# A change to a kernel

A Trainium2 kernel in Tile for eight cores. Each change is traced through the code before it is run; then its result is given, and at the end why.

## The inputs

From the reference program:

~~~python
D_MODEL = 1024
BATCH = 1
SEQ = 1024
DEPTH = 1
CHUNK = 64
N_MEM = 256
RMS_EPS = 1e-6
ATT_HEADS = 16
ATT_KV_HEADS = 2
ATT_HEAD_DIM = 64
ATT_GROUP = ATT_HEADS // ATT_KV_HEADS
ATT_DIM = ATT_HEADS * ATT_HEAD_DIM
KV_DIM = ATT_KV_HEADS * ATT_HEAD_DIM
ATT_WINDOW = 128
WIN_CHUNKS = ATT_WINDOW // CHUNK
BAND = WIN_CHUNKS * CHUNK
NEG_INF = -1e30
RWKV_HEAD = 64
RWKV_HEADS = D_MODEL // RWKV_HEAD
RWKV_DIM = RWKV_HEADS * RWKV_HEAD
LORA_W = 64
LORA_A = 64
LORA_G = 128
RWKV_SHIFT_SIZES = (RWKV_DIM, RWKV_DIM, RWKV_DIM, LORA_W, LORA_A, LORA_G)
RWKV_SHIFT_DIM = 3 * RWKV_DIM + LORA_W + LORA_A + LORA_G
GN_EPS = 64e-5
IN_SIZES = (ATT_DIM, KV_DIM, KV_DIM, RWKV_SHIFT_DIM, D_MODEL, D_MODEL)
D_IN = ATT_DIM + 2 * KV_DIM + RWKV_SHIFT_DIM + 2 * D_MODEL
X_HEADS = 4
X_HEAD_DIM = D_MODEL // X_HEADS
D_FF = 2816
kernel_name = 'hybrid_swa_sinks_rwkv7_macaron_block'
~~~

The reference program's inputs, by name, type and shape, before any split over the cores:

~~~text
x: bfloat16 [1, 1024, 1024]
mem: bfloat16 [1, 256, 1024]
ffn1_norm: bfloat16 [1, 1024]
ffn1_w_gate: bfloat16 [1, 1024, 2816]
ffn1_w_up: bfloat16 [1, 1024, 2816]
ffn1_w_down: bfloat16 [1, 2816, 1024]
mix_norm: bfloat16 [1, 1024]
w_in: bfloat16 [1, 1024, 6656]
attn_sinks: bfloat16 [1, 16]
rwkv_mu: bfloat16 [1, 3328]
rwkv_w0: bfloat16 [1, 1024]
rwkv_w2: bfloat16 [1, 64, 1024]
rwkv_a0: bfloat16 [1, 1024]
rwkv_a2: bfloat16 [1, 64, 1024]
rwkv_g2: bfloat16 [1, 128, 1024]
rwkv_k_k: bfloat16 [1, 1024]
rwkv_k_a: bfloat16 [1, 1024]
rwkv_r_k: bfloat16 [1, 16, 64]
rwkv_ln_w: bfloat16 [1, 1024]
rwkv_ln_b: bfloat16 [1, 1024]
w_out: bfloat16 [1, 1024, 1024]
cross_norm: bfloat16 [1, 1024]
mem_norm: bfloat16 [1, 1024]
w_cq: bfloat16 [1, 1024, 1024]
w_ckv: bfloat16 [1, 1024, 2048]
w_co: bfloat16 [1, 1024, 1024]
ffn2_norm: bfloat16 [1, 1024]
ffn2_w_gate: bfloat16 [1, 1024, 2816]
ffn2_w_up: bfloat16 [1, 1024, 2816]
ffn2_w_down: bfloat16 [1, 2816, 1024]
final_norm: bfloat16 [1024]
~~~

## The kernel

This version passes the check below. Parts that the changes do not touch are left out, as marked.

~~~python
import numpy as np
import concourse.bass as bass
from concourse import mybir
from concourse.replica_groups import get_cc_xor_peer_info
BF = mybir.dt.bfloat16
F32 = mybir.dt.float32
F16 = mybir.dt.float16
AF = mybir.ActivationFunctionType
OP = mybir.AluOpType
AX = mybir.AxisListType
GROUPS = [list(range(8))]
KAPPA = float(np.exp(-0.5))
LEVELS = [1, 2, 4, 8, 16, 32]
def input_shard_spec():
    C = ("core_a", "core_b", "hbm")
    return {
        "ffn1_w_gate": (None, None, "hbm"),
        "ffn1_w_up": (None, None, "hbm"),
        "ffn1_w_down": (None, "hbm", None),
        "ffn2_w_gate": (None, None, "hbm"),
        "ffn2_w_up": (None, None, "hbm"),
        "ffn2_w_down": (None, "hbm", None),
# ... lines 23 to 34 left out
def _consts():
    r = np.arange(128)
    P, S = r // 64, r % 64
    ident = np.eye(128)
# ... lines 39 to 64 left out
    sel = np.zeros((8, 128, 192), np.float32)
    ali = np.zeros((8, 128, 256), np.float32)
    for c in range(8):
        kv = c // 4
# ... lines 69 to 80 left out
def kernel(tc, ins, outs):
# ... lines 82 to 84 left out
    pe, dv, act, pool, sp = nc.tensor, nc.vector, nc.scalar, nc.gpsimd, nc.sync
# ... lines 86 to 91 left out
    def mm(o, l, r, start=True, stop=True, chk=False):
        return pe.matmul(o, l, r, start=start, stop=stop, skip_group_check=chk)
    def after(a, b):
        tc.add_manual_dep(a.ins, b.ins.name, mybir.DependencyInfo(mybir.DependencyClass.NoSync, mybir.DependencyReason.DATA), reason="order")
    with tc.sbuf_pool(name="const", bufs=1) as cp, \
# ... lines 97 to 99 left out
        early = wff1.__enter__()
        x_bf = early.tile([128, 2, 1024], BF, name="x_bf")
        sp.dma_start(out=x_bf[:, 0, :], in_=ins["x"][0][bass.ds(pid * 128, 128), :])
        opid = nc.s_assert_within(pid * 128 + 128 - (pid & 1) * 256, 0, 896)
        sp.dma_start(out=x_bf[:, 1, :], in_=ins["x"][0][bass.ds(opid, 128), :])
        cst = cp.tile([128, carr.shape[1]], BF, name="cst")
        rows1 = cp.tile([8, 128], BF, name="rows1")
        sp.dma_start(out=rows1[:], in_=ins["ffn1_norm"][0].rearrange("(a b) -> a b", b=128))
        sp.dma_start(out=cst[:, 0:coff["gmask"][0]], in_=c_dram[:, 0:coff["gmask"][0]])
        def C(k):
            o, n = coff[k]
            return cst[:, o:o + n]
        ident = C("ident")
        id16_t = cp.tile([128, 128], F16, name="id16")
        dv.tensor_copy(id16_t[:], ident)
        id16 = id16_t[:]
        rows = cp.tile([42, 128], BF, name="rows")
        RI = {}
        PCS = {"ffn1_norm": cp.tile([128, 8], F32, name="pcol1")}
        pcol = cp.tile([128, 42], F32, name="pcol")
        ompc = cp.tile([128, 42], F32, name="ompc")
        hcol = cp.tile([128, 5], F32, name="hcol")
        nhalf = cp.tile([128, 8], F32, name="nhalf")
        pool.memset(nhalf[:], -0.5)
        def small_loads():
            n = 0
            mu = ins["rwkv_mu"]
            small.append(dict(out=cst[:, coff["gmask"][0]:], in_=c_dram[:, coff["gmask"][0]:]))
            for i, nm in enumerate(("mu_r", "mu_k", "mu_v")):
                small.append(dict(out=rows[n:n + 1, :], in_=mu[:, bass.ds(pid * 128 + i * 1024, 128)]))
                RI[nm] = n
                n += 1
            for nm in ("mix_norm", "cross_norm", "mem_norm", "ffn2_norm"):
                small.append(dict(out=rows[n:n + 8, :], in_=ins[nm][0].rearrange("(a b) -> a b", b=128)))
                RI[nm] = n
                n += 8
            small.append(dict(out=rows[n:n + 2, :], in_=mu[0, 3072:3328].rearrange("(a b) -> a b", b=128)))
            RI["mu_u"] = n
            n += 2
            for nm in ("rwkv_w0", "rwkv_a0", "rwkv_k_k", "rwkv_k_a"):
                small.append(dict(out=rows[n:n + 1, :], in_=ins[nm][:, :]))
                RI[nm] = n
                n += 1
            small.append(dict(out=rows[n:n + 1, :], in_=ins["rwkv_r_k"][0].rearrange("a b -> (a b)").unsqueeze(0)))
            RI["r_k"] = n
            n += 1
            assert n == 42
        def col(nm, i=0):
            return pcol[:, RI[nm] + i:RI[nm] + i + 1]
        def omc(nm, i=0):
            return ompc[:, RI[nm] + i:RI[nm] + i + 1]
        xf = wk.tile([128, 1024], F32, name="xf")
        CH = [(0, 256), (256, 256), (512, 256), (768, 256), (1024, 256), (1280, 128)]
        small = []
        def ffn_weights(nm, eng, wp, gate=None, pre_d=None):
            g, u, d = ins[nm + "_w_gate"][0], ins[nm + "_w_up"][0], ins[nm + "_w_down"][0]
            gt, ut, dt_ = [], [], []
            for i, (o, n_) in enumerate(CH):
                for w_, l_, t_ in ((g, gt, "g"), (u, ut, "u")):
                    a = wp.tile([128, 8, n_], BF, tag=f"{t_}{i}", name=f"{nm}{t_}{i}")
                    if gate is not None:
                        pool.tensor_copy(a[0:1, 0, 0:1], gate[0:1, 0, 0:1])
                    eng.dma_start(out=a[:], in_=w_[:, o:o + n_].rearrange("(kt p) f -> p kt f", p=128))
                    if small and i > 0:
                        eng.dma_start(**small.pop(0))
                    l_.append(a)
            if pre_d is not None:
                pre_d()
            for i, (o, n_) in enumerate(CH):
                a = wp.tile([128, n_ // 128, 1024], BF, tag=f"d{i}", name=f"{nm}d{i}")
                if gate is not None:
                    pool.tensor_copy(a[0:1, 0, 0:1], gate[0:1, 0, 0:1])
                eng.dma_start(out=a[:], in_=d[o:o + n_, :].rearrange("(f p) d -> p f d", p=128))
                if small:
                    eng.dma_start(**small.pop(0))
                if small:
                    eng.dma_start(**small.pop(0))
                dt_.append(a)
            return gt, ut, dt_
        last_pow = [None]
        def rstd_of(src, tagp, wk):
            junk = wk.tile([128, 1024], BF, tag="junk", bufs=1, name="junk" + tagp)
            ss = wk.tile([128, 2], F32, tag="ss", bufs=2, name="ss" + tagp)
            for q in range(2):
                act.activation(junk[:, 512 * q:512 * q + 512], src[:, 512 * q:512 * q + 512], AF.Square, scale=1.0 / 32, accum_out=ss[:, q:q + 1])
            r = wk.tile([128, 1], F32, tag="rs", bufs=2, name="rs" + tagp)
            pool.tensor_scalar(ss[:, 0:1], ss[:, 0:1], ss[:, 1:2], 1e-6, OP.add, OP.add)
            last_pow[0] = pool.tensor_tensor(r[:], ss[:, 0:1], nhalf[:, 0:1], OP.pow)
            return r
        def norm_T(src, gain, dst, tagp, ps, wk):
            r = rstd_of(src, tagp, wk)
            h = wk.tile([128, 1024], F16, tag="hrow", bufs=2, name="h" + tagp)
            gc = PCS[gain][:] if gain in PCS else pcol[:, RI[gain]:RI[gain] + 8]
            for q in range(2):
                dv.tensor_scalar(h[:, 512 * q:512 * q + 512], src[:, 512 * q:512 * q + 512], r[:], None, OP.mult)
            for q in range(2):
                pt = ps.tile([128, 4, 128], F16, tag="ps", name=f"pt{q}" + tagp)
                for k in range(4):
                    pe.transpose(pt[:, k, :], h[:, 512 * q + 128 * k:512 * q + 128 * k + 128], id16)
                if q == 0:
                    dv.tensor_tensor(dst[:, 0:4, :], pt[:], gc[:, 0:4].unsqueeze(2).to_broadcast([128, 4, 128]), OP.mult)
                else:
                    for k in range(4):
                        if k < 2:
                            act.activation(dst[:, 4 + k, :], pt[:, k, :], AF.Copy, scale=gc[:, 4 + k:5 + k])
                    dv.tensor_tensor(dst[:, 6:8, :], pt[:, 2:4, :], gc[:, 6:8].unsqueeze(2).to_broadcast([128, 2, 128]), OP.mult)
        pair_no = [0]
        def pair_send(dst, src):
            pair_no[0] += 1
            with tc.collective(replica_groups=GROUPS, shared_outs=[dst], sems=1, stream=f"pair{pair_no[0]}") as cc:
                (sm_,) = cc.sems
                for arm in tc.SwitchCoreId([mybir.EngineType.Pool], n=128):
                    peer = get_cc_xor_peer_info(arm.logical, 1)
                    cc.remote_dma(dst, src, remote_sem=sm_, pid=peer.peer_pid, routing_id=peer.peer_routing_id,
                                  dma_engine_mask=peer.peer_dma_mask)
                cc.wait_inc(sm_, bin(peer.peer_dma_mask).count("1"), acquire=[dst])
        def ffn(nm, hT, w, ps, wk, mid=None):
            lastm = None
            gt, ut, dt_ = w
            a = wk.tile([128, 11, 256], F16, tag="ffact", bufs=1, name="ffact" + nm)
            for i, (o, n_) in enumerate(CH):
                nf = n_ // 128
                pg = ps.tile([128, 2, 256], F32, tag="ps", name="pg")
                pu = ps.tile([128, 2, 256], F32, tag="ps", name="pu")
                for w_, p_ in ((gt[i], pg), (ut[i], pu)):
                    for f in range(nf):
                        for k in range(8):
                            mm(p_[:, f, :], w_[:, k, 128 * f:128 * f + 128], hT[:, k, :], start=k == 0, stop=k == 7)
                s = wk.tile([128, 2, 256], F16, tag="silu", bufs=2, name="silu")
                act.activation(s[:, 0:nf, :], pg[:, 0:nf, :], AF.Silu)
                dv.scalar_tensor_tensor(a[:, 2 * i:2 * i + nf, :], s[:, 0:nf, :], 0.0625, pu[:, 0:nf, :], OP.mult, OP.mult)
            pout = wk.tile([128, 1024], F16, tag="pout", bufs=1, name="pout" + nm)
            prcv = wk.tile([128, 1024], F16, tag="prcv", bufs=1, name="prcv" + nm)
            for t in (1, 0):
                pd = [ps.tile([128, 512], F32, tag="ps", name=f"pd{q}") for q in range(2)]
                for f, q in ([(f, q) for f in range(11) for q in range(2)] if t == 1 else [(f, q) for q in range(2) for f in range(11)]):
                    m_ = mm(pd[q][:], a[:, f, 128 * t:128 * t + 128], dt_[f // 2][:, f % 2, 512 * q:512 * q + 512], start=f == 0, stop=f == 10)
                    if t == 0 and f == 0:
                        after(m_, lastm)
                    lastm = m_
                if t == 1:
                    dv.tensor_copy(pout[:, 0:512], pd[0][:])
                    act.activation(pout[:, 512:1024], pd[1][:], AF.Copy)
                    pair_send(prcv[:], pout[:])
                    if mid is not None:
                        mid(prcv)
                    dv.scalar_tensor_tensor(xf[:], prcv[:], 8.0, xf[:], OP.mult, OP.add)
                else:
                    for q in range(2):
                        dv.scalar_tensor_tensor(xf[:, 512 * q:512 * q + 512], pd[q][:], 8.0, xf[:, 512 * q:512 * q + 512], OP.mult, OP.add)
        small_loads()
        w2a2 = wm.tile([128, 128], BF, name="w2a2")
        small.append(dict(out=w2a2[0:64, :], in_=ins["rwkv_w2"][0]))
        small.append(dict(out=w2a2[64:128, :], in_=ins["rwkv_a2"][0]))
        g2 = wm.tile([128, 128], BF, name="g2")
        small.append(dict(out=g2[:], in_=ins["rwkv_g2"][0]))
        lnwb = wm.tile([128, 2, 128], BF, name="lnwb")
        small.append(dict(out=lnwb[:, 0, :], in_=ins["rwkv_ln_w"][0].partition_broadcast(128)))
        small.append(dict(out=lnwb[:, 1, :], in_=ins["rwkv_ln_b"][0].partition_broadcast(128)))
        skb = wm.tile([128, 1], BF, name="skb")
        for hh in range(2):
            small.append(dict(out=skb[64 * hh:64 * hh + 64, :], in_=ins["attn_sinks"][0, hh:hh + 1].partition_broadcast(64)))
        memt = early.tile([128, 2, 1024], BF, tag="xmem", name="memt")
        w1 = ffn_weights("ffn1", sp, early, pre_d=lambda: sp.dma_start(out=memt[:], in_=ins["mem"][0].rearrange("(a p) d -> p a d", p=128)))
        while small:
            sp.dma_start(**small.pop(0))
        w_in = ins["w_in"][0]
        wl = early.tile([128, 8, 512], BF, name="wl", bufs=1)
        sp.dma_start(out=wl[:, :, 0:256], in_=w_in[:, 4352:4608].rearrange("(kt p) f -> p kt f", p=128))
        sp.dma_start(out=wl[:, :, 256:512], in_=w_in[:, 1024:1280].rearrange("(kt p) f -> p kt f", p=128))
        wckv = early.tile([128, 8, 256], BF, name="wckv", bufs=1)
# ... lines 271 to 273 left out
        wz = wm.tile([128, 8, 384], F32, name="wz")[:].bitcast(BF)
        sel = wm.tile([128, 192], BF, name="sel")
        sp.dma_start(out=sel[:], in_=sel_dram[bass.ds(pid, 1), :, :].rearrange("a p f -> (a p) f"))
        ali = wm.tile([128, 256], F32, name="ali")
        sp.dma_start(out=ali[:], in_=ali_dram[bass.ds(pid, 1), :, :].rearrange("a p f -> (a p) f"))
        def load_wz(rcv):
            for i, base in enumerate((2304, 1280, 3328, 0, 4608, 5632)):
                o = 128 * (1, 0, 2, 3, 4, 5)[i]
                pool.tensor_copy(wz[0:1, 0, o:o + 1], rcv[0:1, 0:1])
                sp.dma_start(out=wz[:, :, o:o + 128],
                             in_=w_in[:, bass.ds(pid * 128 + base, 128)].rearrange("(kt p) f -> p kt f", p=128))
        hT_all = wm.tile([128, 8, 8, 64], F32, name="hT_all")[:].bitcast(F16)
        hT1 = wm.tile([128, 8, 128], F16, name="hT1")
        kvmem = wm.tile([128, 8, 512], F16, name="kvmem")
        ckv_my = wm.tile([128, 512], F16, name="ckv_my")
        u_all = wm.tile([128, 8, 4, 64], F32, name="u_all")[:].bitcast(F16)
        u_my = wm.tile([128, 4, 128], F16, name="u_my")
        def allgather(dst, src, pat="R p f -> S p R f", stream=None):
            with tc.collective(replica_groups=GROUPS, shared_outs=[dst], sems=1, stream=stream) as cc:
                (recv,) = cc.sems
                inc = cc.remote_dma_broadcast_einops(dst, src, remote_sem=recv, repeat=pat)
                cc.wait_inc(recv, inc, acquire=[dst])
        A1a = wm.tile([128, 8, 1024], BF, name="A1a")
        with tc.psum_pool(name="ps1", bufs=8) as ps:
            pr = ps.tile([128, 8], BF, tag="ps", name="pr1")
            pe.transpose(pr[:], rows1[:], ident[0:8, 0:8])
            dv.tensor_copy(PCS["ffn1_norm"][:], pr[:])
            hTf = early.tile([128, 8, 256], F16, tag="hTf", bufs=1, name="hTf1")
            norm_T(x_bf[:, 0, :], "ffn1_norm", hTf[:, :, 0:128], "f1", ps, early)
            norm_T(x_bf[:, 1, :], "ffn1_norm", hTf[:, :, 128:256], "f1o", ps, early)
            dv.tensor_copy(xf[:], x_bf[:, 0, :])
            a1z = pool.memset(A1a[:].rearrange("p k f -> p (k f)"), 0.0)
            after(a1z, last_pow[0])
            hmem = [early.tile([128, 1024], F16, name=f"hmem{a}") for a in range(2)]
            for a in range(2):
                r = rstd_of(memt[:, a, :], f"mm{a}", early)
                dv.tensor_scalar(hmem[a][:], memt[:, a, :], r[:], None, OP.mult)
            ffn("ffn1", hTf, w1, ps, early, mid=load_wz)
            pr = ps.tile([128, 42], BF, tag="ps", name="pr")
            pe.transpose(pr[:], rows[:], ident[0:42, 0:42])
            dv.tensor_copy(pcol[:], pr[:])
            dv.tensor_scalar(ompc[:], pcol[:], -1.0, 1.0, OP.mult, OP.add)
            o = RI["rwkv_w0"]
            dv.tensor_scalar(hcol[:, 0:4], pcol[:, o:o + 4], 0.5, None, OP.mult)
            dv.tensor_scalar(hcol[:, 4:5], hcol[:, 3:4], -1.0, 1.0, OP.mult, OP.add)
            memT = early.tile([128, 8, 256], F16, tag="hTf", bufs=1, name="memT")
            for a in range(2):
                pt = ps.tile([128, 8, 128], F16, tag="ps", name=f"ptmm{a}")
                for k in range(8):
                    pe.transpose(pt[:, k, :], hmem[a][:, 128 * k:128 * k + 128], id16)
                gc = pcol[:, RI["mem_norm"]:RI["mem_norm"] + 8]
                dv.tensor_tensor(memT[:, :, 128 * a:128 * a + 128], pt[:], gc.unsqueeze(2).to_broadcast([128, 8, 128]), OP.mult)
            pm = ps.tile([128, 512], F32, tag="ps", name="pm")
            for k in range(8):
                mm(pm[:, 0:256], wckv[:, k, 0:128], memT[:, k, :], start=k == 0, stop=k == 7)
            for a in range(2):
                for k in range(8):
                    mm(pm[:, 256 + 128 * a:384 + 128 * a], memT[:, k, 128 * a:128 * a + 128], wckv[:, k, 128:256], start=k == 0, stop=k == 7)
            dv.tensor_copy(ckv_my[:], pm[:])
            allgather(kvmem[:], ckv_my[:], stream="kv")
            norm_T(xf[:], "mix_norm", hT1[:], "mx", ps, early)
            allgather(hT_all.rearrange("p r k t -> p r (k t)"), hT1[:].rearrange("p k t -> p (k t)"))
            pu = ps.tile([128, 4, 128], F32, tag="ps", name="pul")
            for i in range(4):
                for k in range(8):
                    mm(pu[:, i, :], wl[:, k, 128 * i:128 * i + 128], hT1[:, k, :], start=k == 0, stop=k == 7)
            dv.tensor_copy(u_my[:], pu[:])
            allgather(u_all.rearrange("p r k t -> p r (k t)"), u_my[:].rearrange("p k t -> p (k t)"), stream="u")
        wff1.__exit__(None, None, None)
        wo_t = wm.tile([128, 8, 1024], BF, name="wo_t")
        pool.tensor_copy(wo_t[0:1, 0, 0:1], hT_all[0:1, 0, 0, 0:1])
        sp.dma_start(out=wo_t[:], in_=ins["w_out"][0].rearrange("(kt p) f -> p kt f", p=128))
        mT_my = wm.tile([128, 8, 128], F16, name="mT_my")
        mT = wm.tile([128, 8, 128], F16, name="mT")
        with tc.psum_pool(name="ps2", bufs=4) as ps, tc.psum_pool(name="psf", bufs=2) as psf, \
                tc.sbuf_pool(name="mix", bufs=1) as mx:
            _mix(tc, nc, mx, ps, psf, mm, dict(
                C=C, ident=ident, id16=id16, hT_all=hT_all, u_all=u_all, wz=wz, col=col, omc=omc, w2a2=w2a2, g2=g2,
                lnwb=lnwb, skb=skb, sel=sel, ali=ali, mT_my=mT_my, A1a=A1a, ins=ins, hcol=hcol, nhalf=nhalf))
        with tc.collective(replica_groups=GROUPS, shared_outs=[mT[:]], sems=1) as cc:
            (recv,) = cc.sems
            inc = cc.remote_dma_broadcast_einops(mT[:], mT_my[:], remote_sem=recv, rearrange="R p S f -> S p R f")
            cc.wait_inc(recv, inc, acquire=[mT[:]])
        with tc.sbuf_pool(name="wpost", bufs=1) as wq_p:
# ... lines 358 to 362 left out
            fnw = wq_p.tile([128, 1024], BF, name="fnw")
            pool.dma_start(out=fnw[:], in_=ins["final_norm"][:].partition_broadcast(128))
            every = wo_t[:]
            with tc.psum_pool(name="ps3", bufs=8) as ps:
                def proj(lhs, w, scale=None):
                    pd = [ps.tile([128, 512], F32, tag="ps", name="pj") for _ in range(2)]
                    for q in range(2):
                        for k in range(8):
                            mm(pd[q][:], lhs[:, k, :], w[:, k, 512 * q:512 * q + 512], start=k == 0, stop=k == 7)
                    for q in range(2):
                        dv.tensor_tensor(xf[:, 512 * q:512 * q + 512], pd[q][:], xf[:, 512 * q:512 * q + 512], OP.add)
                proj(mT, wo)
                hc = wq_p.tile([128, 8, 128], F16, name="hc")
                norm_T(xf[:], "cross_norm", hc[:], "cr", ps, wq_p)
                qT = wq_p.tile([128, 8, 128], F16, name="qT")
                for g in range(2):
                    pq = ps.tile([128, 4, 128], F32, tag="ps", name="pq")
# ... lines 380 to 383 left out
                pb = wq_p.tile([128, 4, 256], F16, name="pb")
                for g in range(2):
                    pscore = ps.tile([128, 2, 256], F32, tag="ps", name="pscore")
# ... lines 387 to 390 left out
                    mxv = wq_p.tile([128, 2], F32, tag="mxv", bufs=2, name="mxv")
                    dv.tensor_reduce(mxv[:], pscore[:], AX.X, OP.max)
                    nm = wq_p.tile([128, 2], F32, tag="nm", bufs=2, name="nm")
                    dv.tensor_scalar(nm[:], mxv[:], -1.0 / 16, None, OP.mult)
                    sm = wq_p.tile([128, 2], F32, tag="sm", bufs=2, name="sm")
                    pe_ = wq_p.tile([128, 2, 256], F32, tag="pexp", bufs=2, name="pexp")
                    for hh in range(2):
                        act.activation(pe_[:, hh, :], pscore[:, hh, :], AF.Exp, bias=nm[:, hh:hh + 1], scale=1.0 / 16, accum_out=sm[:, hh:hh + 1])
                    rc = wq_p.tile([128, 2], F32, tag="rc", bufs=2, name="rc")
# ... lines 400 to 402 left out
                pT = wq_p.tile([128, 8, 128], F16, name="pT")
                ptp = ps.tile([128, 8, 128], F16, tag="ps", name="ptp")
# ... lines 405 to 407 left out
                oT = wq_p.tile([128, 8, 128], F16, name="oT")
                for g in range(2):
                    po = ps.tile([128, 4, 128], F32, tag="ps", name="po")
                    for f in range(4):
                        ft = 4 * g + f
                        for m_ in range(2):
                            mm(po[:, f, :], kvmem[:, ft, 256 + 128 * m_:384 + 128 * m_], pT[:, 2 * (ft // 2) + m_, :], start=m_ == 0, stop=m_ == 1)
                    act.activation(oT[:, 4 * g:4 * g + 4, :], po[:], AF.Copy)
                proj(oT, wc)
                hT2 = wq_p.tile([128, 8, 256], F16, tag="hT2", bufs=1, name="hTf2")
                hTm = wq_p.tile([128, 8, 128], F16, tag="hT", bufs=1, name="hTm")
                norm_T(xf[:], "ffn2_norm", hTm[:], "f2", ps, wq_p)
                hTo = wq_p.tile([128, 8, 128], F16, tag="hTo", bufs=1, name="hTo")
                pair_send(hTo[:].rearrange("p k t -> p (k t)"), hTm[:].rearrange("p k t -> p (k t)"))
                pool.tensor_copy(hT2[:, :, 0:128], hTm[:])
                dv.tensor_copy(hT2[:, :, 128:256], hTo[:])
                ffn("ffn2", hT2, w2, ps, wq_p)
                r = rstd_of(xf[:], "fin", wq_p)
                fin = wq_p.tile([128, 1024], BF, name="fin")
                dv.scalar_tensor_tensor(fin[:], xf[:], r[:], fnw[:], OP.mult, OP.mult)
                allgather(every, fin[:])
                o_v = out[0].rearrange("(r p) f -> p r f", r=8)
                for q in range(2):
                    (sp if q == 0 else act).dma_start(out=o_v[:, 4 * q:4 * q + 4, :], in_=every[:, 4 * q:4 * q + 4, :])
def _mix(tc, nc, mx, ps, psf, mm, E):
    pe, dv, act, pool, sp = nc.tensor, nc.vector, nc.scalar, nc.gpsimd, nc.sync
    id16, C, ident, hT_all, u_all, wz = E["id16"], E["C"], E["ident"], E["hT_all"], E["u_all"], E["wz"]
    col, omc, hcol, nhalf = E["col"], E["omc"], E["hcol"], E["nhalf"]
    def T(shape, dt, name, **kw):
        return mx.tile(shape, dt, name=name, **kw)
    def P1(shape, dt, name):
        return ps.tile(shape, dt, tag="ps", name=name)
    pse_ = tc.psum_pool(name="pse", bufs=2)
    pse = pse_.__enter__()
    def PE1(shape, dt, name):
        return pse.tile(shape, dt, tag="pe", name=name)
    def PF(shape, dt, name):
        return psf.tile(shape, dt, tag="pf", name=name)
    def bc(ap, shape):
        return ap.to_broadcast(shape)
    def idx(h, j):
        return (j // 4) * 8 + h * 4 + j % 4
# ... lines 450 to 474 left out
    PC = T([128, 16], F32, "PC")
# ... lines 476 to 479 left out
    AR = T([128, 8, 2, 128], BF, "AR")
# ... lines 481 to 484 left out
    XF = T([128, 16, 128], BF, "XF")
    GM = T([128, 16, 2, 2, 128], BF, "GM")
    Lm = T([128, 16, 128], BF, "Lm")
    lastc = T([128, 3], F32, "lastc")
    def proj_z(i, nm, zs, g):
        o = 512 * g
        zp = PE1([128, 512], F32, "zp")
# ... lines 492 to 500 left out
        dv.scalar_tensor_tensor(zs[:, o + 1:o + 512], zp[:, 0:511], col(nm), z1[:, 1:512], OP.mult, OP.add)
    def lora_in(i, g, eng):
        r0 = 4 * g
        us_ = T([128, 4, 128], F16, "us", bufs=2, tag="us")
        um = T([128, 4, 128], F16, "um", bufs=6, tag="e")
        uu = u_all[:, r0:r0 + 4, i, :]
        dv.tensor_scalar(um[:], uu, omc("mu_u", i), None, OP.mult)
        eng.scalar_tensor_tensor(us_[:, :, 1:128], uu[:, :, 0:127], col("mu_u", i), um[:, :, 1:128], OP.mult, OP.add)
        f = 1 if g == 0 else 0
        eng.scalar_tensor_tensor(us_[:, f:4, 0:1], u_all[:, r0 + f - 1:r0 + 3, i, 127:128], col("mu_u", i), um[:, f:4, 0:1], OP.mult, OP.add)
        if g == 0:
            dv.tensor_copy(us_[:, 0, 0:1], um[:, 0, 0:1])
        return us_[:].rearrange("p r t -> p (r t)")
# ... lines 514 to 516 left out
        jg = slice(4 * g, 4 * g + 4)
# ... lines 518 to 524 left out
        p1 = PE1([128, 512], F32, "pdw")
# ... lines 526 to 572 left out
        jg = slice(4 * g, 4 * g + 4)
        proj_z(2, "mu_v", zvs, g)
        pt = PE1([128, 4, 128], F32, "ptc")
# ... lines 576 to 579 left out
        pt = PE1([128, 4, 128], BF, "ptA")
# ... lines 581 to 584 left out
        for src, dst in ((Bt, Btk), (Kt, Ktk)):
# ... lines 586 to 597 left out
        for bk, src in ((0, Bt), (1, Kt)):
# ... lines 599 to 612 left out
    def half(t, g, b, w):
        v = t[:, 8 * g:8 * g + 8, :].rearrange("p m (n w b) -> p (m n) w b", w=2, b=b)
        return v[:, :, w, :]
    def half1(t, i, b, w):
        v = t[:, i, :].rearrange("p (n w b) -> p n w b", w=2, b=b)
        return v[:, :, w, :]
    def lvmask(li):
        return C("lv")[:, 64 * li:64 * li + 64]
    def inv_first(g):
        gs = slice(8 * g, 8 * g + 8)
        tq = T([128, 8, 64], BF, "tq", bufs=6, tag="e")
        nsrc = GM[:, gs, 0, 0, :].rearrange("p m (n w) -> p m n w", w=2)[:, :, :, 1]
        dv.tensor_tensor(tq[:], nsrc, bc(lvmask(0).unsqueeze(1), [128, 8, 64]), OP.mult)
        dst = Qb[:, gs, :].rearrange("p m (n w) -> p m n w", w=2)[:, :, :, 1]
        dv.tensor_tensor(dst, tq[:], bc(ident.rearrange("p (n w) -> p n w", w=2)[:, :, 1].unsqueeze(1), [128, 8, 64]), OP.add)
        tt = T([128, 8, 64], BF, "tt", bufs=6, tag="e")
        dv.tensor_tensor(tt[:], Lm[:, gs, :].rearrange("p m (n w) -> p m n w", w=2)[:, :, :, 0], bc(C("l1t").unsqueeze(1), [128, 8, 64]), OP.mult)
        dv.tensor_tensor(Tb[:, gs, :].rearrange("p m (n w) -> p m n w", w=2)[:, :, :, 0], tt[:],
                         bc(ident.rearrange("p (n w) -> p n w", w=2)[:, :, 0].unsqueeze(1), [128, 8, 64]), OP.add)
# ... lines 632 to 655 left out
    def inv_all(g):
        inv_first(g)
        for li in range(1, len(LEVELS)):
            inv_level(li, g)
# ... lines 660 to 676 left out
    gts = T([128, 8, 256], F16, "gts")
    for j in range(0, 8, 2):
        pg = PF([128, 2, 256], F32, "pgate")
        for jj in range(2):
            for k in range(8):
                mm(pg[:, jj, :], hT_all[:, j + jj, k, :], wz[:, k, 512:768], start=k == 0, stop=k == 7)
        act.activation(gts[:, j:j + 2, :], pg[:], AF.Tanh, scale=0.5)
        dv.tensor_scalar(gts[:, j:j + 2, :], gts[:, j:j + 2, :], 0.5, 0.5, OP.mult, OP.add)
    gg = T([128, 8, 128], F16, "gg")
    for g in range(2):
        o = slice(512 * g, 512 * g + 512)
        pg = PF([128, 4, 128], F32, "pg2")
        for j in range(4):
            mm(pg[:, j, :], sgu[:, 512 * g + 128 * j:512 * g + 128 * j + 128], E["g2"][:])
# ... lines 691 to 698 left out
    pre1 = T([128, 8, 128], F16, "pre1")
    pre2 = T([128, 8, 128], F16, "pre2")
    t1 = pre2
    for g in range(2):
        jg = slice(4 * g, 4 * g + 4)
        pt = PF([128, 4, 128], F16, "ptv")
# ... lines 705 to 724 left out
    Yp = [psy.tile([128, 8, 64], F32, name=f"Y{h}") for h in range(2)]
# ... lines 726 to 728 left out
    ZW = wzf[:, 0:2048].rearrange("p (i t) -> p i t", t=128)
    GT = wzf[:, 2048:4096].rearrange("p (a j t) -> p a j t", a=2, t=128)
    HP = wzf[:, 4096:6144].bitcast(F32).rearrange("p (a j t) -> p a j t", a=2, t=64)
    uf = u_all.rearrange("p r k t -> p (r k t)")
    Qp = uf[:, 0:1024].bitcast(BF)
    yn = uf[:, 1024:2048].rearrange("p (j h v) -> p j h v", h=2, v=64)
    yqs = [uf[:, 2048 + 1024 * g:3072 + 1024 * g].bitcast(F32).rearrange("p (h j v) -> p h j v", h=2, v=64) for g in range(2)]
    StA = T([128, 17, 64], BF, "StA")
    def gm(i, bk, ar):
        return GM[:, i, bk, ar, :]
    def operators(g):
        pf = P1([128, 8, 64], F32, "pf")
        for h in range(2):
            for j4 in range(4):
                j = 4 * g + j4
                mm(pf[:, 4 * h + j4, :], gm(idx(h, j), 1, 0), Vc[:, j, 64 * h:64 * h + 64])
        act.activation(XF[:, 8 * g:8 * g + 8, 0:64], pf[:], AF.Copy)
        for h in range(2):
            pz = P1([128, 4, 128], F32, "pz")
            for j4 in range(4):
                i = 8 * g + 4 * h + j4
                mm(pz[:, j4, :], Qb[:, i, :], XF[:, i, :])
            if h == 0:
                act.activation(ZW[:, 8 * g + 4 * h:8 * g + 4 * h + 4, :], pz[:], AF.Copy)
            else:
                dv.tensor_copy(ZW[:, 8 * g + 4 * h:8 * g + 4 * h + 4, :], pz[:])
        for p in range(2):
            pr = slice(64 * p, 64 * p + 64)
            pg = P1([128, 4, 128], F32, "pG")
            mm(pg[:], ident, bc(ident.unsqueeze(1), [128, 4, 128]), start=True, stop=True, chk=True)
            ph = P1([128, 4, 64], F32, "pH")
            for j4 in range(4):
                j = 4 * g + j4
                for h in range(2):
                    hc = slice(64 * h, 64 * h + 64)
                    mm(pg[hc, j4, hc], ZW[pr, idx(h, j), 64:128], Btk[pr, j, hc], start=False, stop=True, chk=True)
                    mm(ph[hc, j4, :], Btk[pr, j, hc], ZW[pr, idx(h, j), 0:64], start=True, stop=False, chk=True)
                    mm(ph[hc, j4, :], Ktk[pr, j, hc], Vc[pr, j, hc], start=False, stop=True, chk=True)
            act.activation(GT[:, p, 4 * g:4 * g + 4, :], pg[:], AF.Copy)
            pcb = PC[:].rearrange("q (j p) -> q p j", p=2)[:, p, 4 * g:4 * g + 4]
            dv.tensor_tensor(HP[:, p, 4 * g:4 * g + 4, :], ph[:], bc(pcb.unsqueeze(2), [128, 4, 64]), OP.mult)
        pq = P1([128, 4, 128], F32, "pqp")
        for h in range(2):
            for j4 in range(4):
                i = 8 * g + 4 * h + j4
                mm(pq[64 * h:64 * h + 64, j4, :], ZW[:, i, 64:128], gm(i, 0, 1))
        dv.tensor_tensor(Qp[:, 512 * g:512 * g + 512].rearrange("p (j t) -> p j t", t=128),
                         pq[:], AR[:, 4 * g:4 * g + 4, 1, :], OP.add)
        for h in range(2):
            for j4 in range(4):
                j = 4 * g + j4
                i = idx(h, j)
                mm(Yp[h][:, j, :], gm(i, 0, 1), ZW[:, i, 0:64], start=False, stop=True, chk=True)
                mm(Yp[h][:, j, :], gm(i, 1, 1), Vc[:, j, 64 * h:64 * h + 64], start=False, stop=True, chk=True)
    def chain(g):
        for c in range(8 * g, 8 * g + 8):
            j, p = c // 2, c % 2
            if c == 0:
                dv.tensor_copy(StA[:, 1, :], HP[:, 0, 0, :])
                continue
            if c < 15:
                pc_ = P1([128, 64], F32, "pchain")
                mm(pc_[:], GT[:, p, j, :], StA[:, c, :])
                dv.scalar_tensor_tensor(StA[:, c + 1, :], pc_[:], PC[:, c:c + 1], HP[:, p, j, :], OP.mult, OP.add)
            for h in range(2):
                hr = slice(64 * h, 64 * h + 64)
                mm(Yp[h][64 * p:64 * p + 64, j, :], Qp[hr, 64 * c:64 * c + 64], StA[hr, c, :], start=False, stop=True, chk=True)
    operators(0)
    chain(0)
# ... lines 798 to 813 left out
    dv.tensor_copy(skf[:], E["skb"][:])
    prb = hf[:, 4096:6144].rearrange("p (c k) -> p c k", k=128)
    PT = hf[:, 6144:8192].rearrange("p (c k) -> p c k", k=128)
    oa = T([128, 8, 128], F16, "oa")
    for g in range(2):
# ... lines 819 to 827 left out
                dv.scalar_tensor_tensor(sc[:, 0, :], p_[:, 0, :], 0.125, E["ali"][:, 128:256], OP.mult, OP.add)
                dv.scalar_tensor_tensor(sc[:, 1:4, :], p_[:, 1:4, :], 0.125, bc(E["ali"][:, 0:128].unsqueeze(1), [128, 3, 128]), OP.mult, OP.add)
            else:
                dv.scalar_tensor_tensor(sc[:, 4 * h4:4 * h4 + 4, :], p_[:], 0.125, bc(E["ali"][:, 0:128].unsqueeze(1), [128, 4, 128]), OP.mult, OP.add)
# ... lines 832 to 839 left out
        pt = PF([128, 8, 128], F16, "ptP")
# ... lines 841 to 844 left out
        for j in range(4):
            for p in range(2):
                c = 2 * (4 * g + j) + p
                for h in range(2):
                    mm(po[64 * p:64 * p + 64, j, h, :], PT[:, c, 64 * h:64 * h + 64], vA[:, 1 if p else 0, 4 * g + j, :])
        dv.tensor_tensor(oa[:, 4 * g:4 * g + 4, :], po[:].rearrange("p a b c -> p a (b c)"), gts[:, 4 * g:4 * g + 4, 0:128], OP.mult)
        dv.tensor_tensor(pre2[:, 4 * g:4 * g + 4, :], pre2[:, 4 * g:4 * g + 4, :], oa[:, 4 * g:4 * g + 4, :], OP.add)
    operators(1)
    chain(1)
    sp.dma_start(out=E["A1a"][:], in_=E["ins"]["w_cq"][0].rearrange("(kt p) f -> p kt f", p=128))
    vs = T([128, 2, 8], F32, "vs")
    rs = T([128, 2, 8], F32, "rsy")
    for g in range(2):
        jg = slice(4 * g, 4 * g + 4)
        yq = yqs[g]
        for h in range(2):
            act.activation(yq[:, h], Yp[h][:, jg, :], AF.Square, scale=0.125)
        dv.tensor_reduce(vs[:, :, jg], yq, AX.X, OP.add)
        pool.tensor_scalar(vs[:, :, jg], vs[:, :, jg], 64e-5, None, OP.add)
        pool.tensor_tensor(rs[:, :, jg], vs[:, :, jg], nhalf[:].rearrange("p (a b) -> p a b", a=2), OP.pow)
        for h in range(2):
            dv.tensor_tensor(yn[:, jg, h, :], Yp[h][:, jg, :], bc(rs[:, h, jg].unsqueeze(2), [128, 4, 64]), OP.mult)
        yn2 = yn[:, jg].rearrange("p a b c -> p a (b c)")
        dv.tensor_tensor(yn2, yn2, pre1[:, jg, :], OP.mult)
        dv.tensor_tensor(yn2, yn2, pre2[:, jg, :], OP.add)
        pt = P1([128, 4, 128], F16, "ptM")
        for j in range(4):
            pe.transpose(pt[:, j, :], yn2[:, j, :], id16)
        act.activation(E["mT_my"][:, jg, :], pt[:], AF.Copy)
    psy_.__exit__(None, None, None)
~~~

## The check

Each version is built for the chip and then run in the instruction-level simulator with its race detector on. The run must end, and the outputs must be finite and agree with the reference within bounds. A version can fail by a data race, a semaphore race, a deadlock, NaN or inf, wrong values, a read of memory that it has not written, or a refusal by the build. The simulator fills memory that was never written with NaN and refuses most reads of bytes that still belong to an earlier tile. Tile gives a tile its slot at its first write; tiles of one tag take their slots in the order in which the code first writes them, while other ready work may be reordered; a deadlock over slots is found when the kernel is built. The race detector takes semaphore waits and drains, with what follows from them, as order. Queue order serves between TensorE's matmuls and transposes, except in the row-tile case below; on another engine it does not order a compute instruction's write after an earlier compute instruction's read, whatever the distance. It also counts as data races, when nothing orders them, two engines on one PSUM bank and 32-partition quadrant, reads included; two matmuls from different row tiles of one tiling mode into one bank and quadrant; and two Pool instructions in which different Q7 cores both read or both write the same 16 partitions, the cores being counted from each operand's start partition. A wait on an engine's compute instruction covers its earlier compute instructions. Most reads of SBUF or PSUM bytes last written under another tensor's name are refused, padding included.

## Change 1, to the kernel above

~~~diff
--- before.py
+++ after.py
@@ -151,9 +151,9 @@
         xf = wk.tile([128, 1024], F32, name="xf")
         CH = [(0, 256), (256, 256), (512, 256), (768, 256), (1024, 256), (1280, 128)]
         small = []
-        def ffn_weights(nm, eng, wp, gate=None, pre_d=None):
-            g, u, d = ins[nm + "_w_gate"][0], ins[nm + "_w_up"][0], ins[nm + "_w_down"][0]
-            gt, ut, dt_ = [], [], []
+        def ffn_weights(nm, eng, wp, gate=None):
+            g, u = ins[nm + "_w_gate"][0], ins[nm + "_w_up"][0]
+            gt, ut = [], []
             for i, (o, n_) in enumerate(CH):
                 for w_, l_, t_ in ((g, gt, "g"), (u, ut, "u")):
                     a = wp.tile([128, 8, n_], BF, tag=f"{t_}{i}", name=f"{nm}{t_}{i}")
@@ -163,19 +163,19 @@
                     if small and i > 0:
                         eng.dma_start(**small.pop(0))
                     l_.append(a)
-            if pre_d is not None:
-                pre_d()
+            return gt, ut
+        def ffn_down(nm, eng, wp, gate=None):
+            d, dt_ = ins[nm + "_w_down"][0], []
             for i, (o, n_) in enumerate(CH):
                 a = wp.tile([128, n_ // 128, 1024], BF, tag=f"d{i}", name=f"{nm}d{i}")
                 if gate is not None:
                     pool.tensor_copy(a[0:1, 0, 0:1], gate[0:1, 0, 0:1])
                 eng.dma_start(out=a[:], in_=d[o:o + n_, :].rearrange("(f p) d -> p f d", p=128))
-                if small:
-                    eng.dma_start(**small.pop(0))
-                if small:
-                    eng.dma_start(**small.pop(0))
+                for _ in range(2):
+                    if small:
+                        eng.dma_start(**small.pop(0))
                 dt_.append(a)
-            return gt, ut, dt_
+            return dt_
         last_pow = [None]
         def rstd_of(src, tagp, wk):
             junk = wk.tile([128, 1024], BF, tag="junk", bufs=1, name="junk" + tagp)
@@ -213,7 +213,7 @@
                     cc.remote_dma(dst, src, remote_sem=sm_, pid=peer.peer_pid, routing_id=peer.peer_routing_id,
                                   dma_engine_mask=peer.peer_dma_mask)
                 cc.wait_inc(sm_, bin(peer.peer_dma_mask).count("1"), acquire=[dst])
-        def ffn(nm, hT, w, ps, wk, mid=None):
+        def ffn(nm, hT, w, ps, wk, mid=None, mid_pe=None):
             lastm = None
             gt, ut, dt_ = w
             a = wk.tile([128, 11, 256], F16, tag="ffact", bufs=1, name="ffact" + nm)
@@ -224,7 +224,7 @@
                 for w_, p_ in ((gt[i], pg), (ut[i], pu)):
                     for f in range(nf):
                         for k in range(8):
-                            mm(p_[:, f, :], w_[:, k, 128 * f:128 * f + 128], hT[:, k, :], start=k == 0, stop=k == 7)
+                            mm(p_[:, f, :], w_[:, k, 128 * f:128 * f + 128], hT[:, :, k, :], start=k == 0, stop=k == 7)
                 s = wk.tile([128, 2, 256], F16, tag="silu", bufs=2, name="silu")
                 act.activation(s[:, 0:nf, :], pg[:, 0:nf, :], AF.Silu)
                 dv.scalar_tensor_tensor(a[:, 2 * i:2 * i + nf, :], s[:, 0:nf, :], 0.0625, pu[:, 0:nf, :], OP.mult, OP.mult)
@@ -243,10 +243,13 @@
                     pair_send(prcv[:], pout[:])
                     if mid is not None:
                         mid(prcv)
-                    dv.scalar_tensor_tensor(xf[:], prcv[:], 8.0, xf[:], OP.mult, OP.add)
+                    if mid_pe is not None:
+                        mid_pe()
                 else:
-                    for q in range(2):
-                        dv.scalar_tensor_tensor(xf[:, 512 * q:512 * q + 512], pd[q][:], 8.0, xf[:, 512 * q:512 * q + 512], OP.mult, OP.add)
+                    src = [(pd[0], 0), (prcv, 0), (prcv, 512), (pd[1], 512)]
+                    for p_, o in src:
+                        s_ = prcv[:, o:o + 512] if p_ is prcv else p_[:]
+                        dv.scalar_tensor_tensor(xf[:, o:o + 512], s_, 8.0, xf[:, o:o + 512], OP.mult, OP.add)
         small_loads()
         w2a2 = wm.tile([128, 128], BF, name="w2a2")
         small.append(dict(out=w2a2[0:64, :], in_=ins["rwkv_w2"][0]))
@@ -260,7 +263,9 @@
         for hh in range(2):
             small.append(dict(out=skb[64 * hh:64 * hh + 64, :], in_=ins["attn_sinks"][0, hh:hh + 1].partition_broadcast(64)))
         memt = early.tile([128, 2, 1024], BF, tag="xmem", name="memt")
-        w1 = ffn_weights("ffn1", sp, early, pre_d=lambda: sp.dma_start(out=memt[:], in_=ins["mem"][0].rearrange("(a p) d -> p a d", p=128)))
+        w1 = ffn_weights("ffn1", sp, early)
+        sp.dma_start(out=memt[:], in_=ins["mem"][0].rearrange("(a p) d -> p a d", p=128))
+        w1 = w1 + (ffn_down("ffn1", sp, early),)
         while small:
             sp.dma_start(**small.pop(0))
         w_in = ins["w_in"][0]
@@ -276,8 +281,9 @@
         sp.dma_start(out=sel[:], in_=sel_dram[bass.ds(pid, 1), :, :].rearrange("a p f -> (a p) f"))
         ali = wm.tile([128, 256], F32, name="ali")
         sp.dma_start(out=ali[:], in_=ali_dram[bass.ds(pid, 1), :, :].rearrange("a p f -> (a p) f"))
-        def load_wz(rcv):
-            for i, base in enumerate((2304, 1280, 3328, 0, 4608, 5632)):
+        def load_wz(rcv, sect):
+            for i in sect:
+                base = (2304, 1280, 3328, 0, 4608, 5632)[i]
                 o = 128 * (1, 0, 2, 3, 4, 5)[i]
                 pool.tensor_copy(wz[0:1, 0, o:o + 1], rcv[0:1, 0:1])
                 sp.dma_start(out=wz[:, :, o:o + 128],
@@ -298,9 +304,9 @@
             pr = ps.tile([128, 8], BF, tag="ps", name="pr1")
             pe.transpose(pr[:], rows1[:], ident[0:8, 0:8])
             dv.tensor_copy(PCS["ffn1_norm"][:], pr[:])
-            hTf = early.tile([128, 8, 256], F16, tag="hTf", bufs=1, name="hTf1")
-            norm_T(x_bf[:, 0, :], "ffn1_norm", hTf[:, :, 0:128], "f1", ps, early)
-            norm_T(x_bf[:, 1, :], "ffn1_norm", hTf[:, :, 128:256], "f1o", ps, early)
+            hTf = early.tile([128, 2, 8, 128], F16, tag="hTf", bufs=1, name="hTf1")
+            norm_T(x_bf[:, 0, :], "ffn1_norm", hTf[:, 0], "f1", ps, early)
+            norm_T(x_bf[:, 1, :], "ffn1_norm", hTf[:, 1], "f1o", ps, early)
             dv.tensor_copy(xf[:], x_bf[:, 0, :])
             a1z = pool.memset(A1a[:].rearrange("p k f -> p (k f)"), 0.0)
             after(a1z, last_pow[0])
@@ -308,29 +314,29 @@
             for a in range(2):
                 r = rstd_of(memt[:, a, :], f"mm{a}", early)
                 dv.tensor_scalar(hmem[a][:], memt[:, a, :], r[:], None, OP.mult)
-            ffn("ffn1", hTf, w1, ps, early, mid=load_wz)
-            pr = ps.tile([128, 42], BF, tag="ps", name="pr")
-            pe.transpose(pr[:], rows[:], ident[0:42, 0:42])
-            dv.tensor_copy(pcol[:], pr[:])
-            dv.tensor_scalar(ompc[:], pcol[:], -1.0, 1.0, OP.mult, OP.add)
-            o = RI["rwkv_w0"]
-            dv.tensor_scalar(hcol[:, 0:4], pcol[:, o:o + 4], 0.5, None, OP.mult)
-            dv.tensor_scalar(hcol[:, 4:5], hcol[:, 3:4], -1.0, 1.0, OP.mult, OP.add)
             memT = early.tile([128, 8, 256], F16, tag="hTf", bufs=1, name="memT")
-            for a in range(2):
-                pt = ps.tile([128, 8, 128], F16, tag="ps", name=f"ptmm{a}")
-                for k in range(8):
-                    pe.transpose(pt[:, k, :], hmem[a][:, 128 * k:128 * k + 128], id16)
-                gc = pcol[:, RI["mem_norm"]:RI["mem_norm"] + 8]
-                dv.tensor_tensor(memT[:, :, 128 * a:128 * a + 128], pt[:], gc.unsqueeze(2).to_broadcast([128, 8, 128]), OP.mult)
+            def mid_pe():
+                pr = ps.tile([128, 42], BF, tag="ps", name="pr")
+                pe.transpose(pr[:], rows[:], ident[0:42, 0:42])
+                dv.tensor_copy(pcol[:], pr[:])
+                dv.tensor_scalar(ompc[:], pcol[:], -1.0, 1.0, OP.mult, OP.add)
+                o = RI["rwkv_w0"]
+                dv.tensor_scalar(hcol[:, 0:4], pcol[:, o:o + 4], 0.5, None, OP.mult)
+                dv.tensor_scalar(hcol[:, 4:5], hcol[:, 3:4], -1.0, 1.0, OP.mult, OP.add)
+                for a in range(2):
+                    pt = ps.tile([128, 8, 128], F16, tag="ps", name=f"ptmm{a}")
+                    for k in range(8):
+                        pe.transpose(pt[:, k, :], hmem[a][:, 128 * k:128 * k + 128], id16)
+                    gc = pcol[:, RI["mem_norm"]:RI["mem_norm"] + 8]
+                    dv.tensor_tensor(memT[:, :, 128 * a:128 * a + 128], pt[:], gc.unsqueeze(2).to_broadcast([128, 8, 128]), OP.mult)
+            ffn("ffn1", hTf, w1, ps, early, mid=lambda r_: load_wz(r_, range(4)), mid_pe=mid_pe)
             pm = ps.tile([128, 512], F32, tag="ps", name="pm")
             for k in range(8):
                 mm(pm[:, 0:256], wckv[:, k, 0:128], memT[:, k, :], start=k == 0, stop=k == 7)
             for a in range(2):
                 for k in range(8):
                     mm(pm[:, 256 + 128 * a:384 + 128 * a], memT[:, k, 128 * a:128 * a + 128], wckv[:, k, 128:256], start=k == 0, stop=k == 7)
-            dv.tensor_copy(ckv_my[:], pm[:])
-            allgather(kvmem[:], ckv_my[:], stream="kv")
+            act.activation(ckv_my[:], pm[:], AF.Copy)
             norm_T(xf[:], "mix_norm", hT1[:], "mx", ps, early)
             allgather(hT_all.rearrange("p r k t -> p r (k t)"), hT1[:].rearrange("p k t -> p (k t)"))
             pu = ps.tile([128, 4, 128], F32, tag="ps", name="pul")
@@ -339,9 +345,12 @@
                     mm(pu[:, i, :], wl[:, k, 128 * i:128 * i + 128], hT1[:, k, :], start=k == 0, stop=k == 7)
             dv.tensor_copy(u_my[:], pu[:])
             allgather(u_all.rearrange("p r k t -> p r (k t)"), u_my[:].rearrange("p k t -> p (k t)"), stream="u")
+            load_wz(u_all[:, 0, 0, :], range(4, 6))
+            pool.tensor_copy(kvmem[0:1, 0, 0:1], u_all[0:1, 0, 0, 0:1])
+            allgather(kvmem[:], ckv_my[:], stream="kv")
         wff1.__exit__(None, None, None)
         wo_t = wm.tile([128, 8, 1024], BF, name="wo_t")
-        pool.tensor_copy(wo_t[0:1, 0, 0:1], hT_all[0:1, 0, 0, 0:1])
+        pool.tensor_copy(wo_t[0:1, 0, 0:1], kvmem[0:1, 0, 0:1])
         sp.dma_start(out=wo_t[:], in_=ins["w_out"][0].rearrange("(kt p) f -> p kt f", p=128))
         mT_my = wm.tile([128, 8, 128], F16, name="mT_my")
         mT = wm.tile([128, 8, 128], F16, name="mT")
@@ -349,7 +358,7 @@
                 tc.sbuf_pool(name="mix", bufs=1) as mx:
             _mix(tc, nc, mx, ps, psf, mm, dict(
                 C=C, ident=ident, id16=id16, hT_all=hT_all, u_all=u_all, wz=wz, col=col, omc=omc, w2a2=w2a2, g2=g2,
-                lnwb=lnwb, skb=skb, sel=sel, ali=ali, mT_my=mT_my, A1a=A1a, ins=ins, hcol=hcol, nhalf=nhalf))
+                lnwb=lnwb, skb=skb, sel=sel, ali=ali, mT_my=mT_my, A1a=A1a, ins=ins, after=after, hcol=hcol, nhalf=nhalf))
         with tc.collective(replica_groups=GROUPS, shared_outs=[mT[:]], sems=1) as cc:
             (recv,) = cc.sems
             inc = cc.remote_dma_broadcast_einops(mT[:], mT_my[:], remote_sem=recv, rearrange="R p S f -> S p R f")
@@ -414,13 +423,10 @@
                             mm(po[:, f, :], kvmem[:, ft, 256 + 128 * m_:384 + 128 * m_], pT[:, 2 * (ft // 2) + m_, :], start=m_ == 0, stop=m_ == 1)
                     act.activation(oT[:, 4 * g:4 * g + 4, :], po[:], AF.Copy)
                 proj(oT, wc)
-                hT2 = wq_p.tile([128, 8, 256], F16, tag="hT2", bufs=1, name="hTf2")
-                hTm = wq_p.tile([128, 8, 128], F16, tag="hT", bufs=1, name="hTm")
-                norm_T(xf[:], "ffn2_norm", hTm[:], "f2", ps, wq_p)
-                hTo = wq_p.tile([128, 8, 128], F16, tag="hTo", bufs=1, name="hTo")
-                pair_send(hTo[:].rearrange("p k t -> p (k t)"), hTm[:].rearrange("p k t -> p (k t)"))
-                pool.tensor_copy(hT2[:, :, 0:128], hTm[:])
-                dv.tensor_copy(hT2[:, :, 128:256], hTo[:])
+                hT2 = wq_p.tile([128, 2, 8, 128], F16, tag="hT2", bufs=1, name="hTf2")
+                norm_T(xf[:], "ffn2_norm", hT2[:, 0], "f2", ps, wq_p)
+                pair_send(hT2[:, 1].rearrange("p k t -> p (k t)"), hT2[:, 0].rearrange("p k t -> p (k t)"))
+                w2 = w2 + (ffn_down("ffn2", sp, wq_p, gate=hT2[:, 1]),)
                 ffn("ffn2", hT2, w2, ps, wq_p)
                 r = rstd_of(xf[:], "fin", wq_p)
                 fin = wq_p.tile([128, 1024], BF, name="fin")
@@ -680,8 +686,10 @@
         for jj in range(2):
             for k in range(8):
                 mm(pg[:, jj, :], hT_all[:, j + jj, k, :], wz[:, k, 512:768], start=k == 0, stop=k == 7)
-        act.activation(gts[:, j:j + 2, :], pg[:], AF.Tanh, scale=0.5)
+        last_tanh = act.activation(gts[:, j:j + 2, :], pg[:], AF.Tanh, scale=0.5)
         dv.tensor_scalar(gts[:, j:j + 2, :], gts[:, j:j + 2, :], 0.5, 0.5, OP.mult, OP.add)
+    ltab = act.preload_act_table_set("natural_log_exp_and_others")
+    E["after"](ltab, last_tanh)
     gg = T([128, 8, 128], F16, "gg")
     for g in range(2):
         o = slice(512 * g, 512 * g + 512)
@@ -793,6 +801,29 @@
             for h in range(2):
                 hr = slice(64 * h, 64 * h + 64)
                 mm(Yp[h][64 * p:64 * p + 64, j, :], Qp[hr, 64 * c:64 * c + 64], StA[hr, c, :], start=False, stop=True, chk=True)
+    vs = T([128, 2, 8], F32, "vs")
+    rs = T([128, 2, 8], F32, "rsy")
+    eps = T([128, 1], F32, "eps")
+    pool.memset(eps[:], 64e-5)
+    def gn(g):
+        jg = slice(4 * g, 4 * g + 4)
+        yq = yqs[g]
+        for h in range(2):
+            act.activation(yq[:, h], Yp[h][:, jg, :], AF.Square, scale=0.125)
+        dv.tensor_reduce(vs[:, :, jg], yq, AX.X, OP.add)
+        act.activation(vs[:, :, jg], vs[:, :, jg], AF.Ln, bias=eps[:])
+        act.activation(rs[:, :, jg], vs[:, :, jg], AF.Exp, scale=-0.5)
+        p1 = pre1.rearrange("p j (h v) -> p j h v", h=2)
+        for h in range(2):
+            dv.tensor_tensor(yn[:, jg, h, :], Yp[h][:, jg, :], p1[:, jg, h, :], OP.mult)
+        rsb = bc(rs[:, :, jg].rearrange("p h j -> p j h").unsqueeze(3), [128, 4, 2, 64])
+        dv.tensor_tensor(yn[:, jg], yn[:, jg], rsb, OP.mult)
+        yn2 = yn[:, jg].rearrange("p a b c -> p a (b c)")
+        dv.tensor_tensor(yn2, yn2, pre2[:, jg, :], OP.add)
+        pt = P1([128, 4, 128], F16, "ptM")
+        for j in range(4):
+            pe.transpose(pt[:, j, :], yn2[:, j, :], id16)
+        act.activation(E["mT_my"][:, jg, :], pt[:], AF.Copy)
     operators(0)
     chain(0)
     vA = T([128, 2, 8, 64], F16, "vA")
@@ -849,26 +880,9 @@
                     mm(po[64 * p:64 * p + 64, j, h, :], PT[:, c, 64 * h:64 * h + 64], vA[:, 1 if p else 0, 4 * g + j, :])
         dv.tensor_tensor(oa[:, 4 * g:4 * g + 4, :], po[:].rearrange("p a b c -> p a (b c)"), gts[:, 4 * g:4 * g + 4, 0:128], OP.mult)
         dv.tensor_tensor(pre2[:, 4 * g:4 * g + 4, :], pre2[:, 4 * g:4 * g + 4, :], oa[:, 4 * g:4 * g + 4, :], OP.add)
+    gn(0)
     operators(1)
     chain(1)
     sp.dma_start(out=E["A1a"][:], in_=E["ins"]["w_cq"][0].rearrange("(kt p) f -> p kt f", p=128))
-    vs = T([128, 2, 8], F32, "vs")
-    rs = T([128, 2, 8], F32, "rsy")
-    for g in range(2):
-        jg = slice(4 * g, 4 * g + 4)
-        yq = yqs[g]
-        for h in range(2):
-            act.activation(yq[:, h], Yp[h][:, jg, :], AF.Square, scale=0.125)
-        dv.tensor_reduce(vs[:, :, jg], yq, AX.X, OP.add)
-        pool.tensor_scalar(vs[:, :, jg], vs[:, :, jg], 64e-5, None, OP.add)
-        pool.tensor_tensor(rs[:, :, jg], vs[:, :, jg], nhalf[:].rearrange("p (a b) -> p a b", a=2), OP.pow)
-        for h in range(2):
-            dv.tensor_tensor(yn[:, jg, h, :], Yp[h][:, jg, :], bc(rs[:, h, jg].unsqueeze(2), [128, 4, 64]), OP.mult)
-        yn2 = yn[:, jg].rearrange("p a b c -> p a (b c)")
-        dv.tensor_tensor(yn2, yn2, pre1[:, jg, :], OP.mult)
-        dv.tensor_tensor(yn2, yn2, pre2[:, jg, :], OP.add)
-        pt = P1([128, 4, 128], F16, "ptM")
-        for j in range(4):
-            pe.transpose(pt[:, j, :], yn2[:, j, :], id16)
-        act.activation(E["mT_my"][:, jg, :], pt[:], AF.Copy)
+    gn(1)
     psy_.__exit__(None, None, None)
~~~

### Trace

1. Hunks in order.
- `ffn_weights` returns `gt, ut`. The new `ffn_down` does the down loads with tags d0..d5.
- `ffn` gains `mid_pe`, and its matmul operand becomes `hT[:, :, k, :]`.
- The `prcv` add moves from the t=1 branch to the t=0 branch, in halves.
- The `memt` DMA now sits between the gate/up and down loads.
- `load_wz` takes `sect`.
- hTf becomes `[128, 2, 8, 128]` (tag hTf).
- pcol and memT work moves into `mid_pe` (PSUM tag ps, bufs=8).
- ckv_my goes to ScalarE. The kv gather moves behind the u gather, with a Pool write of one kvmem element.
- The wo_t gate reads kvmem.
- ffn2: hT2 is both source and destination of `pair_send`. The down loads are gated on it.
- `_mix`: a table preload with an order edge, then `gn(g)` replaces the final loop. `gn(0)` now stands before `operators(1)`.

2. FFN weights. For ffn1, `w1 = ffn_weights(...)` is a pair and `w1 + (ffn_down("ffn1", sp, early),)` is a triple, which `gt, ut, dt_ = w` unpacks. The memt DMA keeps its place. `for _ in range(2): if small:` pops the same two per trip, and the following `while small` empties the list, so all 42 rows are still written. For ffn2 the call that makes w2 is left out; with the printed function it yields a pair, and the added triple element closes the unpacking.

3. Operand shape. hTf is 2·8·128·2 = 4096 B, as 8·256·2 was. At k=0 the moving operand is `[128, 2, 128]`, steps 1024 and 1, so N=256; at k=7 the offset is 896 within each half. Column order is half 0 then half 1, i.e. own tokens 0:128 and peer 128:256, as before. The output `p_[:, f, :]` is 256 wide. Does the builder accept 256 against (2,128)? The element counts agree; the printed lines show no check on the dimension split. This remains a small unknown of the builder. `norm_T` writes `dst[:, 0:4, :]`, `dst[:, 4 + k, :]` and `dst[:, 6:8, :]` on a `[128, 8, 128]` view, so all eight k are filled.

4. hTf slot. memT has tag hTf, bufs=1. `tile()` is called before `ffn`, but the slot comes at the first write, inside `mid_pe`. All readers of hTf are the gate/up matmuls, coded before the t=1 matmuls, hence before `mid_pe`. Could a reader of the old tile come after the new one's write? Down matmuls read `a` and `dt_`, not hT. The cycle suspicion closes there.

5. PSUM slots in ffn1. After the pg/pu rounds come pd0, pd1 (t=1), pr, ptmm0, ptmm1, then pd0, pd1 (t=0): seven tiles on eight slots, each at most 2048 B (ptmm: 8·128·2 = 2048). The t=1 pd tiles are released by copies into pout, which wait on no remote event. `after(m_, lastm)` orders t=0 behind t=1, and the second half of t=0 behind its first. The transposes need hmem and rows, both available without the peer. No wait points backwards.

6. xf update. t=0 runs (pd[0],0), (prcv,0), (prcv,512), (pd[1],512). Each half of xf gets one pd and one prcv, scale 8.0: the same sum as before. Each instruction has at most one PSUM input. prcv is written by the collective with `acquire=[dst]` before this read in the code. The values match.

7. Early constants. pcol, ompc and hcol are written in `mid_pe`, inside `ffn`; the first readers are the memT products just after and `norm_T(xf, "mix_norm")` later. ffn1's norm uses PCS. No read comes before the write.

8. load_wz. Trips 0..3 use bases 2304, 1280, 3328, 0 with o = 128, 0, 256, 384; trips 4 and 5 use 4608, 5632 with o = 512, 640. Together all 768 columns. The gating argument for the second call is `u_all[:, 0, 0, :]`, and `rcv[0:1, 0:1]` is one element of it. u_all is filled by the gather before. The gates read `wz[:, k, 512:768]` later in `_mix`, after the DMAs in code order.

9. kv gather. Pool writes `kvmem[0:1, 0, 0:1]` from u_all, then peers write kvmem. Could a peer's write overtake the local one? The local write is an earlier tracked access of `shared_outs=[dst]`. The final `allgather(every, ...)` likewise reuses wo_t after local readers and writers, so the collective must hold peers until this core's destination is free. All cores issue hT, u, kv in the same order, and u does not depend on kv: no cycle. ckv_my is fully written, 512 columns, by a ScalarE read of PSUM. The wo_t gate reads kvmem after the gather.

10. hT2 as source and destination. The source is `hT2[:, 0]` (bytes 0..2047) and the destination `hT2[:, 1]` (2048..4095), disjoint. norm_T's first write gives the slot; then the collective takes half 1. Peers' earlier data in those bytes belongs to closed pools, whose releases the slot grant covers. The gate copy reads `hT2[0:1, 1, 0, 0]` after the wait, writes `a[0:1, 0, 0:1]`, and the DMA overwrites all of `a`. PE reads both halves after. Every byte has a writer; growth is zero (4096 against 4096+2048+2048).

11. Table preload. `ltab` is ordered after the last Tanh in the gate loop. Any later function outside the set costs a reload, since the Trainium skill's ScalarE page says the back end puts a load before every activation that needs one; its warning on missing functions is thereby met. Whether the method returns an object with `.ins` is builder behaviour.

12. gn's arithmetic. Square with scale 0.125 summed over 64 gives the mean square; `Ln(vs + 64e-5)` then `Exp(-0.5·)` gives the old power. The input is positive, so no NaN. eps is written by Pool memset before ACT reads it as a `[128,1]` fp32 pointer. The product order becomes (Y·pre1)·rs + pre2, algebraically equal. fp16 holds Y·pre1 unless extreme; no printed line indicates that.

13. gn's shapes. `pre1.rearrange("p j (h v) -> ...")` is called on a tile, not on `pre1[:]`; the tensor form of rearrange exists, though the printed passing code slices its tiles first. rsb has free steps (1,4), (8,2), (0,64): three free dims, against yn `[128,4,2,64]`. Element (j,h) picks rs[h, j], right. Yp is the only PSUM input.

14. gn(0) before operators(1): is Y complete? chain(0) runs c=0..7, j=0..3; c=0 adds no state term, c=7 adds j=3, p=1. operators(0) added j=0..3. operators(1) and chain(1) touch j=4..7 only (c=8→j=4, c=15→j=7). gn(0) reads `jg` = 0:4. Complete.

15. Bank conflict? Yp[h] is one bank (8·64·4 = 2048 B). ACT Square and DVE multiplication on columns 0:256 now neighbour matmuls on columns 256:512 of the same bank. The Trainium skill's PSUM page says bank and quadrant count, not address. Tile serializes any same-bank pair of two engines within a tensor, and Yp[h] is one tensor; that closes ACT-DVE and PE-reader pairs. The reads do not change has_written bits, and the Yp matmuls have start=False, so accumulation in j=4..7 is unharmed.

16. Scratch. yn is uf 1024:2048, yqs[0] 2048:3072, yqs[1] 3072:4096; operators(1) writes Qp 512:1024 only. Disjoint, and all under u_all. lora reads of u_all precede in code. pre2 for g=0 has received oa before `gn(0)`. ptM takes a P1 slot, freed by its ACT copy, before operators(1)'s pf: no cycle.

17. Weighing. No fault follows from the printed lines. The riskiest new access is gn(0)'s read of Yp banks beside operators(1)'s matmuls, closed by bank-level dependencies within one tensor and by j ranges 0..3 and 4..7. Residual doubts are builder acceptance of the matmul shape, tile-level rearrange and the preload call. The forecast is a pass.

Verdict before the run: it passes the check (chance of passing: 80 in 100).

### Result

The version produced NaN or inf.

~~~text
concourse.bass_interp.WorkerFailure: Worker process crashed during simulation: 1 (exit code 1), 2 (exit code 1), 3 (exit code 1), 4 (exit code 1), 5 (exit code 1), 6 (exit code 1), 7 (exit code 1), 8 (exit code 1)
Worker 1 raised bass_rust.NonfiniteError: u_all_230 has 10879 nonfinite elements, 16.60003662109375%
(The other workers' errors are in this exception's `raised`, and on stderr.)
~~~

## Trying a fix

Worker 1 reports 10879 nonfinite elements, 16.60003662109375%, in `u_all_230`: a checked range of 65536, or 512 per partition. That size fits `yn[:, jg]`, fp16 scratch inside `u_all`. The new `gn` stores raw `Yp[h]` times `pre1` there before `rs` is applied. Magnitudes above 65504 become inf in fp16, and `rsb` cannot undo that. The old loop multiplied by `rs` while reading PSUM, so fp16 held only normalised values. The size would also fit an fp32 `yq` or a u slice, but the change enlarges no value there, so overflow is the likely cause. The line storing the unscaled product set it off. A repair can give that product fp32 range; `yq` is free after `tensor_reduce` and keeps the new order.

~~~diff
--- before.py
+++ after.py
@@ -816,7 +816,7 @@
         p1 = pre1.rearrange("p j (h v) -> p j h v", h=2)
         for h in range(2):
-            dv.tensor_tensor(yn[:, jg, h, :], Yp[h][:, jg, :], p1[:, jg, h, :], OP.mult)
+            dv.tensor_tensor(yq[:, h], Yp[h][:, jg, :], p1[:, jg, h, :], OP.mult)
         rsb = bc(rs[:, :, jg].rearrange("p h j -> p j h").unsqueeze(3), [128, 4, 2, 64])
-        dv.tensor_tensor(yn[:, jg], yn[:, jg], rsb, OP.mult)
+        dv.tensor_tensor(yn[:, jg], yq.rearrange("p h j v -> p j h v"), rsb, OP.mult)
         yn2 = yn[:, jg].rearrange("p a b c -> p a (b c)")
         dv.tensor_tensor(yn2, yn2, pre2[:, jg, :], OP.add)
~~~

The unscaled product now stays in fp32, and `yn` first receives the value after `rs`, the range that the passing version held. `yqs[g]` is disjoint from `yn` and `Qp`, needs no new space, and its rewrite is a tracked access after `tensor_reduce`. The rearranged read matches `rsb` in order j, h, v. The remaining risk is a misread source of the nonfinite values, or a later race or value fault in the feed-forward part that this stop hid. Chance of passing: 76 in 100.

The patched version passed the check.

The pass confirms that the unscaled product stored in `yn` was the fault; it does not show which instruction raised the message. Each instruction that stored the product wrote only 256 elements per partition, so the 512 of the message fit a later access to the whole of `yn[:, jg]`. The patch cures it: the product stays in fp32 `yq`, and fp16 first holds it after `rsb`. The two edited lines were tested together, and the patched version was not run on a chip. No part of the change is given up, and the product still does not wait for `rs`.

## Why change 1 failed

The deciding rule is the range of fp16, with the dtype taken from the code. `rs` is the inverse root of a mean square over 64 values, so before the change |Y·rs| was at most 8 ahead of `pre1`.

On a chip this would do harm too (not run): fp16 cannot hold these products, whether they become infinite or are clamped, and they flow into `mT_my`.

The trace in hindsight. Step 12 reached the place and closed it wrongly: "algebraically equal. fp16 holds Y·pre1 unless extreme; no printed line indicates that." Equality in real numbers was taken for equality with an fp16 intermediate, and the size of `Yp` was assumed. Step 17's "No fault follows from the printed lines" rests on that closing, and its residual doubts leave this range out. The printed code gave a warning: the FFN is scaled for a narrow range, with `0.0625` before the fp16 tile `a` and `8.0` after the sum. The patched version keeps the new order of factors, so the order alone was harmless; the dtype of the tile between them was not.

Step 10 miscounted: its own 4096 against 4096+2048+2048 is a saving of 4096 B per partition, not "growth is zero". Step 13's doubt about `pre1.rearrange` is settled by the pass, since the patched version keeps that line. Step 9 inferred peer ordering partly from the passing use of `every`.

To carry over. When a change moves a normalising factor behind another product, bound the new intermediate in the dtype of the tile that stores it; here an fp32 PSUM value was stored in fp16 before its `rs` was applied.
